# A change to a kernel

A Trainium2 kernel in raw Bass. Each change is traced through the code before it is run; then its result is given, and at the end why.

## The inputs

From the reference program:

~~~python
D_MODEL = 1024
BATCH = 1
SEQ = 512
DEPTH = 1
HEAD_DIM = 64
ATT_GROUPS = ((128, 1), (512, 4), (2048, 16))
HEADS_PER_GROUP = 4
N_ATT_HEADS = HEADS_PER_GROUP * len(ATT_GROUPS)
ATT_WIDTH = N_ATT_HEADS * HEAD_DIM
ATT_MERGED = HEADS_PER_GROUP * HEAD_DIM
BLK = 128
POOL_WINDOWS = (2, 4, 8, 16)
POOL_GROUP_WIDTH = 3 * D_MODEL // 16
POOL_WIDTH = POOL_GROUP_WIDTH * len(POOL_WINDOWS)
D_FF = 4 * D_MODEL
N_IN = 3 * ATT_WIDTH + POOL_WIDTH + 2 * D_MODEL
NORM_EPS = 1e-6
ALIBI_MAX_BIAS = 8.0
RET_W = 3 * D_MODEL // 8
RET_HEADS = RET_W // HEAD_DIM
HGRN_W = 3 * D_MODEL // 8
HGRN_HEADS = HGRN_W // HEAD_DIM
HGRN_DK = HEAD_DIM
GLA_W = D_MODEL // 4
GLA_HEADS = GLA_W // HEAD_DIM
GLA_DK = HEAD_DIM // 2
GLA_QK = GLA_HEADS * GLA_DK
GLA_GATE_RANK = 16
GLA_TAU = 16.0
D_MIX = RET_W + HGRN_W + GLA_W
CHUNK = 64
ROPE_BASE = 10000.0
EPS = 1e-6
F_MIN = 1e-30
N_GROUPS = 4
EXPERTS_PER_GROUP = 8
N_EXPERTS = N_GROUPS * EXPERTS_PER_GROUP
TOP_K_INNER = 2
N_MOD = 6
def setup_inputs(seed=0):
    out = dict(first_inputs(seed))
    for name, value in second_inputs(seed + 1).items():
        if name != "x":
            out[name + "_2"] = value
    return out
def setup_inputs(seed=0):
    import zlib
    import numpy as np
    out = dict(_drawn_inputs(seed))
    spreads = {}
    factors = {'norm_mix_g': 3.695,
     'norm_mlp_g': 2.948,
     'norm_mix_2': 6.343,
     'norm_ffn_2': 4.684,
     'ret_norm_2': 8.0,
     'hgrn_norm_2': 8.0,
     'gla_ba_2': 7.512,
     'gla_norm_2': 8.0,
     'router_group_b_2': 35.589,
     'router_expert_b_2': 22.605,
     'norm_final_2': 8.824}
    for name, (base, spread) in spreads.items():
        noise = np.random.default_rng([zlib.crc32(name.encode()), seed]).standard_normal(out[name].shape)
        drawn = base * np.exp(spread * noise) if base else spread * noise
        out[name] = jnp.asarray(drawn.astype(out[name].dtype))
    for name, factor in factors.items():
        out[name] = (out[name] * factor).astype(out[name].dtype)
    return out
~~~

## The kernel

This version passes the check below. Parts that the changes do not touch are left out, as marked.

~~~python
import numpy as np
import concourse.bass as bass
from concourse import mybir
from contextlib import ExitStack
F32 = mybir.dt.float32
F32R = mybir.dt.float32r
I32 = mybir.dt.int32
U32 = mybir.dt.uint32
ACT = mybir.ActivationFunctionType
ALU = mybir.AluOpType
AX = mybir.AxisListType
P = 128
S = 512
D = 1024
NC = S // P
KD = D // P
EPS = 1e-6
UNIT = 2048
NU_A, NU_V, NU_B, NU_C, NU_D, NU_E, NU_F, NU_G = 3, 1, 6, 2, 1, 13, 4, 32
# ... lines 20 to 27 left out
H0 = G0 + NU_G
NU_H, NU_I, NU_J, NU_K = 4, 4, 8, 4
I0 = H0 + NU_H
# ... lines 31 to 57 left out
HALF = D // 2
KP = 6
def build(nc, t):
    ctx = ExitStack()
    with ctx:
# ... lines 63 to 71 left out
        VH = es("v_high", [P, KD, S], F32R)
        VL = es("v_low", [P, KD, S], F32R)
        UH = es("u_high", [P, KD, S], F32R)
        UL = es("u_low", [P, KD, S], F32R)
# ... lines 76 to 80 left out
        X = sb("x", [P, NC, D])
        IDN = sb("ident", [P, P])
        COLS = sb("cols", [P, 72])
# ... lines 84 to 89 left out
        PS = ctx.enter_context(nc.psum_tensor("ps", [P, 8, 512], F32))
# ... lines 91 to 117 left out
        ACC = ar(9216, 6144)
# ... lines 119 to 122 left out
        MROW = ar(7168, 1024).rearrange("p (x n) -> p x n", x=2)
# ... lines 124 to 155 left out
        WR, WRA, WRB = [ar(o, 288).rearrange("p (k n) -> p k n", k=KD) for o in (15872, 16160, 16896)]
# ... lines 157 to 161 left out
        XTR = EXPF[:, 20480:22528].rearrange("p (b k n) -> p b k n", b=2, k=KD)
# ... lines 163 to 217 left out
        norm_sq, norm_rs, norm_xn, norm_tr, norm_ft, norm_hi, norm_lo = [
# ... lines 219 to 228 left out
        def norm_act(act, j, ks, gain=None):
            for k in ks:
                act.wait_ge(norm_tr, KD * j + k + 1)
                src = PS[:, norm_bank(j, k), :]
                if gain is not None:
                    act.activation(UH[:, k, :], src, ACT.Copy, scale=COLS[:, gain + k:gain + k + 1]).then_inc(norm_hi, 1)
                else:
                    act.activation(UH[:, k, :], src, ACT.Identity, scale=MODC[:, 8 + k:9 + k], bias=MODC[:, k:k + 1]).then_inc(norm_hi, 1)
        RS_MIX = 4 * NC
        def norm_pool_chunk(pool, j, c):
            pool.wait_ge(norm_sq, NC * j + c + 1)
            pool.tensor_scalar(SS[:, c:c + 1], SS[:, c:c + 1], 1.0 / D, EPS, ALU.mult, ALU.add).then_inc(norm_rs, 1)
            pool.wait_ge(norm_rs, 2 * (NC * j + c) + 1)
            pool.tensor_tensor(SS[:, 4 + c:5 + c], SS[:, c:c + 1], COLS[:, 60:61], ALU.pow).then_inc(norm_rs, 1)
        def norm_pe_chunks(pe, j):
            for c in range(NC):
                pe.wait_ge(norm_xn, NC * j + c + 1)
                for k in range(KD):
# ... lines 247 to 257 left out
        def norm_dve(dve, j, gain=None):
            for k in range(KD):
                dve.wait_ge(norm_hi, KD * j + k + 1)
                src, hi = PS[:, norm_bank(j, k), :], UH[:, k, :].bitcast(F32)
                if gain is not None:
                    dve.scalar_tensor_tensor(UL[:, k, :], src, COLS[:, gain + k:gain + k + 1], hi, ALU.mult, ALU.subtract).then_inc(norm_lo, 1)
                else:
                    dve.scalar_tensor_tensor(FT[:, k % 2, :], src, MODC[:, 8 + k:9 + k], hi, ALU.mult, ALU.subtract).then_inc(norm_ft, 1)
                    dve.wait_ge(norm_ft, k + 1)
                    dve.tensor_scalar(UL[:, k, :], FT[:, k % 2, :], MODC[:, k:k + 1], None, ALU.add).then_inc(norm_lo, 1)
        def split_hi(act, base, i, s):
# ... lines 269 to 271 left out
            act.activation(WH[:, 1 - s, :], RAW[:, 1 - s, :], ACT.Copy).then_inc(hi_ready, 1)
# ... lines 273 to 289 left out
        def feature(pe, slot, m, mw, width, src, bank, rows=P, kc=KD, norm=None):
            for k in range(kc):
                if norm is not None:
                    pe.wait_ge(norm_lo, KD * norm + k + 1)
                last = three(pe, PS[0:mw, bank, :], wpair(slot, k * width + m * mw, mw, rows),
                             (src[0][0:rows, k, :], src[1][0:rows, k, :]), k == 0, k == kc - 1)
            return last
        def tokens(pe, slot, src, ks, bank, chunk, start, stop, between=None):
            for c in range(NC):
                if between is not None and c == NC - 1:
                    between()
                for k in range(4):
                    last = three(pe, PS[:, bank + c, :], (src[0][:, ks + k, P * c:P * c + P], src[1][:, ks + k, P * c:P * c + P]),
# ... lines 303 to 326 left out
        relu_d, sq_d, hid_hi, hid_lo, mo_chunk, mo_add = [sem(x) for x in (
            "relu_done", "square_done", "hid_hi", "hid_lo", "mo_chunk", "mo_add")]
# ... lines 329 to 332 left out
        mod_mm, mod_d, mrow_out = [sem(x) for x in ("mod_mm", "mod_copied", "mod_row_out")]
# ... lines 334 to 384 left out
        def total(p, lev, right):
            n, at = 512 >> lev, 512 - (1024 >> lev)
            x = gated(p)[2] if lev == 0 else TOT[:, min(p, 3), at:at + n]
            return x.rearrange("p (n two) -> p n two", two=2)[:, :, right:right + 1].broadcast_to([P, n // 2, 1 << lev])
# ... lines 389 to 401 left out
        def exps(n):
            return sum(2 * len(steps[m][2]) for m in range(n))
        pieces = ((0, 0, P, 0), (1, 0, 64, 0), (1, 64, P, 1), (2, 0, P, 1), (3, 0, P, 2), (4, 0, 64, 2), (4, 64, P, 3), (5, 0, P, 3))
        def pool_sum(a, r0, r1, g):
            return PODD[r0:r1, a - 1, :] if g % 2 else PEVEN[r0:r1, a, :]
        def st_col(g, q, hh):
            return (24, 32, 40)[g] + 2 * q + hh
        NCONST, NLATE = 2, 3
        @block.sync
        def _(sp):
            sp.dma_start(X[:, 0, :], t["x"][:, 0, :]).then_inc(chunk_in[0], 16)
            sp.dma_start(COLS[:, :], t["cols"]).then_inc(const_in, 16)
            sp.dma_start(X[:, 2, :], t["x"][:, 2, :]).then_inc(chunk_in[2], 16)
            sp.dma_start(IDN[:, :], t["ident"]).then_inc(const_in, 16)
            for s in range(2):
                sp.dma_start(RAW[:, s, :], t["w"][s, :, :]).then_inc(loaded[s], 16)
            sp.dma_start(PINV, t["pool_inv"]).then_inc(late_in, 16)
            sp.dma_start(BIAS, t["bias"]).then_inc(late_in, 16)
            sp.dma_start(ONESB[:, :], t["ones_block"]).then_inc(late_in, 16)
            def stream(base, i, s):
                sp.wait_ge(hi_ready, 2 * i + base + s + 1)
                sp.wait_ge(lo_ready, 2 * i + base + s + 1)
                sp.dma_start(RAW[:, s, :], t["w"][bass.ds(2 * i + base + s + 2, 1), :, :].rearrange("o p n -> p (o n)")).then_inc(loaded[s], 16)
            with sp.Fori(0, (G0 - 2) // 2) as i:
                for s in range(2):
                    stream(0, i, s)
            def mlp(gi):
                for s in range(8):
                    stream(G0 - 2, 4 * gi + s // 2, s % 2)
                    if s < 6:
                        if first(gi) and s < 2:
                            sp.wait_ge(acc_init, 1)
                        else:
                            sp.wait_ge(ada_d, 6 * gi + s - 1)
                        sp.dma_start(ADA[:, s % 2, :], t["w_ada"][bass.ds(6 * gi + s, 1), :, :].rearrange("o p n -> p (o n)")).then_inc(ada_in[s % 2], 16)
            peeled(sp, 4, mlp)
            for n in range(H0, K0):
                stream(0, (n - 2) // 2, n % 2)
                if n == H0:
                    sp.wait_ge(ada_d, 24)
                    sp.dma_start(TRG[:, 0, :].bitcast(I32), t["positions"].partition_broadcast(P)).then_inc(pos_in, 16)
                    sp.wait_ge(mod_mm, 3)
                    sp.dma_start(PERM, t["perm"]).then_inc(pos_in, 16)
                    sp.wait_ge(mod_d, 4)
                    sp.dma_start(t["mod_row"][0, :].rearrange("(x j n) -> j x n", x=2, j=4), MROW[0:P:32, :, :]).then_inc(mrow_out, 16)
            stream(0, (K0 - 2) // 2, 0)
            stream(0, (K0 - 2) // 2, 1)
            sp.wait_ge(ga_mm, 1)
            for j in range(3):
                if j == 2:
                    sp.dma_start(MASK, t["masks"].bitcast(U32)).then_inc(mask_in, 16)
                    sp.wait_ge(ret_a, 4)
                for hh in range(2):
                    sp.dma_start(DT[:, j % 2, hh, :], t["decay"][2 * j + hh, :, :]).then_inc(d_in[j % 2], 16)
            stream(0, K0 // 2, 0)
            def expert_part(b, part, signal):
                w = slice(UNIT * part, UNIT * part + UNIT)
                sp.dma_start(SLOTS[b][:, w], t["w_exp"][b, :, w]).then_inc(signal[b], 16)
            sp.wait_ge(ret_a, 12)
            expert_part(5, 2, dn_in)
            sp.wait_ge(ret_o, 3)
            sp.wait_ge(mrow_out, 16)
            sp.dma_start(GMB, t["mod_row"][0, 0:D].partition_broadcast(P)).then_inc(gm_in, 16)
            sp.wait_ge(pass_o, 3)
            expert_part(1, 1, gu_in)
            stream(0, K0 // 2, 1)
            sp.wait_ge(lvl_s, STEP[1, 8] + 1)
            expert_part(1, 2, dn_in)
            sp.wait_ge(lvl_q, decayed(2, 7))
            sp.wait_ge(lvl_k, behind(2, 7))
            expert_part(6, 2, dn_in)
            sp.wait_ge(hn_lo, 6)
            expert_part(0, 2, dn_in)
            sp.wait_ge(hn_lo, 8)
            def expert_weights(b):
                slot, e = place(b) % RING, t["w_exp"][b, :, :]
                before = place(b) - RING
                if before == OVER_AT:
                    sp.wait_ge(over_step, STEPS * n + 10)
                    before = None
                elif before > OVER_AT:
                    before -= 1
                if b >= RING and before is not None:
# ... lines 485 to 491 left out
            for r, cols in ((1, MODC[:, 0:8]), (2, MODC[:, 8:16])):
                sp.dma_start(cols, t["mod_row"][0, D * r:D * r + D].rearrange("(k p) -> p k", p=P), allow_slow_non_contiguous=True).then_inc(moe_in, 16)
# ... lines 494 to 497 left out
            for h in range(2):
                sp.dma_start(GH[64 * h:64 * h + 64, :], t["mod_row"][0, 3 * D + HALF * h:3 * D + HALF * h + HALF].partition_broadcast(64)).then_inc(moe_in, 16)
# ... lines 500 to 547 left out
        def pt_copy(act, n):
# ... lines 549 to 552 left out
            act.activation(PTB[:, n % 2, 0:nb, :], PS[:, 2:4, :].rearrange("p b (c n) -> p (b c) n", c=4)[:, 0:nb, :],
                           ACT.Copy).then_inc(att_p, 1)
        def pair_out(act, n):
            g, q, cs = steps[n]
            if cs[-1] == NC - 1:
                act.wait_ge(att_o, n + 1)
                src = PS[:, 4 + pair_of(n) % 2, :]
                dst = OT[:, q, g, :]
                if g:
                    src = src.rearrange("p (r i) -> p r i", r=4)
                    dst = dst.rearrange("p (i r) -> p r i", r=4)
                act.activation(dst, src, ACT.Copy).then_inc(att_c, 1)
        @block.scalar
        def _(act):
# ... lines 567 to 571 left out
            act.activation(WH[:, 0, :], RAW[:, 0, :], ACT.Copy).then_inc(hi_ready, 1)
            norm_act(act, 0, range(KD), 0)
            def clear_y(i):
                if i == 0:
                    act.wait_ge(xg_zero, 1)
                act.dma_start(t["y"][2 * P * i:2 * P * i + 2 * P, :].rearrange("(p a) n -> p a n", a=2), ZERO.unsqueeze(1).broadcast_to([P, 2, D])).then_inc(stored, 16)
            for n in range(A0, V0):
                split_hi(act, 0, n // 2, n % 2)
                act.wait_ge(unit_done, n + 1)
                act.activation(PZ[:, 2 * n:2 * n + 2, :], PS[:, 2 * (n % 2):2 * (n % 2) + 2, :], ACT.Copy).then_inc(z_out, 1)
# ... lines 582 to 585 left out
            act.activation(VT[:, :, 0:256], PS[:, 2:4, :].rearrange("p b (c n) -> p (b c) n", c=2), ACT.Copy).then_inc(z_out, 1)
            for n in range(B0, C0):
# ... lines 588 to 590 left out
                if j % 3 == 0:
                    act.activation(QK[:, 2 * j:2 * j + 2, :], PS[:, b:b + 2, :], ACT.Copy).then_inc(z_out, 1)
                else:
                    act.activation(QK[:, 2 * j:2 * j + 2, :].rearrange("p a (r i) -> p a r i", r=4),
                                   PS[:, b:b + 2, :].rearrange("p a (i r) -> p a r i", r=4), ACT.Copy).then_inc(z_out, 1)
            for n in range(C0, D0):
                split_hi(act, 0, n // 2, n % 2)
                if n == C0:
                    act.wait_ge(pooled, 1 + len(pieces))
                    act.activation(VH[:, 0:KP, :], PZ, ACT.Copy).then_inc(pool_hi, 1)
            act.wait_ge(unit_done, D0)
            for c in (0, 2):
                act.activation(VT[:, c:c + 2, 256:768], PS[:, 4 + c:6 + c, :], ACT.Copy).then_inc(z_out, 1)
            hi(act, E0)
            for a in range(KP):
                act.wait_ge(mix_mm, 1) if a < 3 else act.wait_ge(unit_done, E0)
                act.activation(VH[:, a, :], PS[:, a, :], ACT.Copy, scale=COLS[:, 8 + a:9 + a]).then_inc(mix_out, 1)
            def gate_copy(tile):
# ... lines 609 to 612 left out
                act.activation(STAGE[:, tile % 4, :], PS[:, 6 + m, :], ACT.Copy).then_inc(gate_cp, 1)
# ... lines 614 to 643 left out
            def att_high(q):
                act.wait_ge(at_d, q + 1)
                act.activation(ATH[:, q, :], OT[:, q, 0, :], ACT.Copy).then_inc(at_hi, 1)
            def branch_high(k):
                act.wait_ge(mg_d if k < 2 else t2_d, 1 if k < 2 else 2 * (k // 2) + 1)
                act.activation(UH[:, k, :], MG[:, k, :], ACT.Copy).then_inc(mg_hi, 1)
# ... lines 650 to 654 left out
                gate_sigmoid(1, j)
            hi(act, E0 + 11)
            att_high(1)
            hi(act, E0 + 12)
            act.activation(CA[:, :], COLS[:, 24:32], ACT.Sigmoid).then_inc(c_act, 1)
            hi(act, F0)
            for k in range(4):
                branch_high(k)
            for n in range(F0, G0):
                split_hi(act, 0, n // 2, n % 2)
                if n == F0:
                    for k in range(4, KD):
                        branch_high(k)
            squares(act, 1, wo_add, 4)
            norm_act(act, 1, range(KD), 16)
            def mlp(gi):
                for s in range(8):
                    split_hi(act, G0, 4 * gi + s // 2, s % 2)
                    if s < 4:
                        act.wait_ge(unit_done, 8 * gi + G0 + s + 1)
                        act.activation(RL[:, s % 2, :, :], PS[:, 2 * (s % 2):2 * (s % 2) + 2, :], ACT.Relu).then_inc(relu_d, 1)
                        act.wait_ge(sq_d, 4 * gi + s + 1)
                        act.activation(VH[:, 2 * s:2 * s + 2, :], SQ[:, s % 2, :, :], ACT.Copy).then_inc(hid_hi, 1)
                    if final(gi) and s >= 6:
                        half_squares(s - 6)
            def half_squares(h):
                cols = slice(HALF * h, HALF * h + HALF)
                for c in range(NC):
                    act.wait_ge(mo_add, 25 + 4 * h + c)
                    if h or c >= 2:
                        act.wait_ge(br_sq, 8 * h + 2 * c - 3)
                    act.activation(SQO[:, c % 2, :], X[:, c, cols], ACT.Square, scale=D ** -0.5, accum_out=BN[:, h, c:c + 1]).then_inc(br_sq, 1)
                    act.wait_ge(gain_d, 4 * h + c + 1)
                    if h or c >= 2:
                        act.wait_ge(br_sq, 8 * h + 2 * c - 2)
                    act.activation(SQO[:, 2 + c % 2, :], XN[:, c, cols], ACT.Square, scale=D ** -0.5, accum_out=BN[:, 2 + h, c:c + 1]).then_inc(br_sq, 1)
            with act.Fori(0, 3) as gi:
                mlp(gi)
# ... lines 693 to 707 stand in the diff
                    act.wait_ge(trig, 2)
                    act.activation(SINS, TRG[:, 2, :], ACT.Sin, scale=COLS[:, 53:54]).then_inc(trig, 1)
                    act.activation(COS, TRG[:, 3, :], ACT.Sin).then_inc(trig, 1)
                if n % 2:
                    h = (n - H0) // 2
                    act.wait_ge(unit_done, n + 1)
                    for c in (0, 2):
                        act.activation(V2[:, c:c + 2, HALF * h:HALF * h + HALF], PS[:, 4 * h + c:4 * h + c + 2, :], ACT.Copy).then_inc(z2_out, 1)
            act.wait_ge(trig, 4)
            for n in range(I0, J0):
                split_hi(act, 0, n // 2, n % 2)
                act.wait_ge(unit_done, n + 1)
                if n >= I0 + 2:
                    act.wait_ge(g2_out, n - I0 - 1)
                act.activation(SG[:, n % 2, :, :], PS[:, 2 * (n % 2):2 * (n % 2) + 2, :], ACT.Sigmoid).then_inc(gsig, 1)
            for n in range(J0, J0 + 3):
                split_hi(act, 0, n // 2, n % 2)
                act.wait_ge(unit_done, n + 1)
                j = n - J0
                act.activation(RQK[:, 2 * j:2 * j + 2, :], PS[:, 2 * (n % 2):2 * (n % 2) + 2, :], ACT.Copy).then_inc(z2_out, 1)
            for n in range(J0 + 3, J0 + 6):
                split_hi(act, 0, n // 2, n % 2)
                act.wait_ge(unit_done, n + 1)
                j = n - J0 - 3
                act.wait_ge(g2_out, 4)
                if j == 2:
                    act.wait_ge(hf_d, 3)
                act.activation(SG[:, n % 2, :, :], PS[:, 2 * (n % 2):2 * (n % 2) + 2, :], ACT.Sigmoid).then_inc(hsig, 1)
                if j == 2:
                    act.wait_ge(perm_mm, 6)
                act.activation(HK[:, j, :], PS[:, 2 * (n % 2) + 1, :], ACT.Sigmoid, scale=-1.0).then_inc(hsig, 1)
            n = J0 + 6
            split_hi(act, 0, n // 2, n % 2)
            act.wait_ge(unit_done, n + 1)
            act.activation(GQ, PS[:, 0, :], ACT.Copy, scale=float(np.float32(32.0 ** -0.5))).then_inc(z2_out, 1)
            act.activation(GK, PS[:, 1, :], ACT.Copy).then_inc(z2_out, 1)
            n = J0 + 7
            split_hi(act, 0, n // 2, n % 2)
            act.wait_ge(ga_mm, 1)
            act.wait_ge(rope_d, 6)
            act.activation(GA, PS[0:16, 6, :], ACT.Copy).then_inc(z2_out, 1)
            act.wait_ge(unit_done, n + 1)
            act.wait_ge(hf_d, 9)
            act.activation(GT[:, 0, :], PS[:, 7, :], ACT.Identity, bias=COLS[:, 51:52]).then_inc(ga_f, 1)
# ... lines 752 to 759 left out
            def evict(i):
# ... lines 761 to 763 left out
                act.activation(OB, PS[:, 6, :], ACT.Copy).then_inc(hn_sq, 1)
                act.activation(SQT, PS[:, 6, :], ACT.Square).then_inc(hn_sq, 1)
            def root(i):
                act.wait_ge(hn_mm, 2 * i + 1)
                act.activation(RD, PS[:, 7, 0:S:64], ACT.Sqrt, bias=COLS[:, 58:59]).then_inc(hn_rt, 1)
            def high(i):
                act.wait_ge(hn_d, 3 * i + 3)
                act.activation(VH[:, TILE[i], :], G2[:, TILE[i], :], ACT.Copy).then_inc(hn_hi, 1)
# ... lines 772 to 775 left out
            def far_scores(s):
                p, lev = ORDER[s]
                act.wait_ge(lvl_s, s + 1)
                if lev == 7:
                    act.activation(off_scores(p).rearrange("p h (x t) -> p h x t", t=P)[:, :, 0:6:5, :], score_banks(s)[:, :, 0:256].rearrange("p h (x t) -> p h x t", x=2), ACT.Copy).then_inc(lvl_b, 1)
                else:
                    act.activation(off_scores(p)[:, :, 128:640], score_banks(s), ACT.Copy).then_inc(lvl_b, 1)
# ... lines 783 to 802 left out
            def x_first(c):
# ... lines 804 to 806 left out
                act.activation(XTR[:, c % 2, 0:4, :], PS[:, 2 * (c % 2), :].rearrange("p (k n) -> p k n", k=4), ACT.Copy).then_inc(xr_a, 1)
            def square(c):
                act.wait_ge(wo2_add, 5 + c)
                act.activation(H2[:, c, :], X[:, c, :], ACT.Square, scale=D ** -0.5, accum_out=SS[:, c:c + 1]).then_inc(norm_sq, 1)
            def h2_row(c):
                act.wait_ge(norm_rs, RS_MIX + 2 * c + 2)
                act.activation(H2[:, c, :], X[:, c, :], ACT.Copy, scale=SS[:, 4 + c:5 + c]).then_inc(h2_d, 1)
# ... lines 814 to 825 left out
            act.activation(XTR[:, 1, 4:8, :], PS[:, 3, :].rearrange("p (k n) -> p k n", k=4), ACT.Copy).then_inc(xr_a, 1)
# ... lines 827 to 844 left out
            for c in range(NC):
                act.wait_ge(xr_tr, NC + c + 1)
                act.activation(YW[:, c, :].rearrange("p (h n) -> p h n", h=2), PS[:, SUM_BANK[c]:SUM_BANK[c] + 2, :], ACT.Square, scale=D ** -0.5, accum_out=SS[:, c:c + 1]).then_inc(norm_sq, 1)
                act.wait_ge(norm_sq, NC * 3 + c + 1)
                act.activation(SS[:, 4 + c:5 + c], SS[:, c:c + 1], ACT.Sqrt, bias=COLS[:, 58:59]).then_inc(norm_rs, 1)
        @block.vector
        def _(dve):
# ... lines 852 to 873 left out
            for a in range(KP):
                dve.wait_ge(mix_out, a + 1)
                dve.scalar_tensor_tensor(VL[:, a, :], PS[:, a, :], COLS[:, 8 + a:9 + a], VH[:, a, :].bitcast(F32),
# ... lines 877 to 880 left out
            for n, (g, q, cs) in enumerate(steps):
# ... lines 882 to 884 left out
                if g == 0:
# ... lines 886 to 891 left out
                    else:
                        for hh in range(2):
                            last = dve.scalar_tensor_tensor(sums[:, hh, :, :], PS[:, hh, :].rearrange("p (c k) -> p c k", c=2), 0.125,
                                                            tab[:, hh, :].unsqueeze(1).broadcast_to([P, 2, 256]), ALU.mult, ALU.add)
                            link.inc(last)
                        link.wait()
                else:
# ... lines 899 to 901 left out
                    for hh in range(2):
                        last = dve.scalar_tensor_tensor(sums[:, hh, :, :], PS[:, hh, :].rearrange("p (c k) -> p c k", c=4), 0.125,
                                                        tab[:, hh, :].unsqueeze(1).broadcast_to([P, NC, P]), ALU.mult, ALU.add)
# ... lines 905 to 924 left out
            dve.tensor_tensor(WT, TOP.unsqueeze(2).broadcast_to(every), minus_max, ALU.subtract).then_inc(stat, 1)
# ... lines 926 to 929 left out
            dve.tensor_tensor(WT, WT, NORM.unsqueeze(2).broadcast_to(every), ALU.mult).then_inc(stat, 1)
# ... lines 931 to 982 left out
            for n in range(F0, G0):
                split_lo(dve, 0, n // 2, n % 2)
                if n == F0:
                    for k in range(4, KD):
                        branch_low(k)
                if n % 2:
                    h = (n - F0) // 2
                    for c in range(NC):
# ... lines 991 to 994 left out
                        xs = X[:, c, HALF * h:HALF * h + HALF]
# ... lines 996 to 999 left out
            dve.tensor_tensor(CA[:, :], CA[:, :], COLS[:, 24:32], ALU.mult).then_inc(c_act, 1)
# ... lines 1001 to 1003 left out
            def mlp(gi):
                for s in range(8):
# ... lines 1006 to 1012 left out
                    if s < 6:
# ... lines 1014 to 1018 left out
                        part = ACC[:, UNIT * (s % 3):UNIT * (s % 3) + UNIT]
                        dve.scalar_tensor_tensor(part, ADA[:, s % 2, :], CA[:, bass.ds(2 * gi + s // 3, 1)], part,
                                                 ALU.mult, ALU.add).then_inc(ada_d, 1)
                    if s in (5, 7):
                        h = (s - 5) // 2
                        for c in range(NC):
# ... lines 1025 to 1028 left out
                            xs = X[:, c, HALF * h:HALF * h + HALF]
                            dve.tensor_tensor(xs, xs, PS[:, 4 * (1 - h) + c, :], ALU.add).then_inc(mo_add, 1)
                            if final(gi) and h:
                                gained(1, c)
                                if c:
                                    scaled(c - 1, slice(0, D))
# ... lines 1035 to 1038 left out
            def gained(h, c):
                cols = slice(HALF * h, HALF * h + HALF)
                dve.wait_ge(mo_add, 25 + 4 * h + c)
# ... lines 1042 to 1046 left out
            scaled(3, slice(0, HALF))
            scaled(3, slice(HALF, D))
            dve.wait_ge(mod_mm, 1)
            dve.tensor_copy(MODC[:, 0:8], PS[:, 0, 0:8]).then_inc(mod_d, 1)
            dve.scalar_tensor_tensor(MODC[:, 8:16], PS[:, 0, 8:16], 1.0, COLS[:, 43:51], ALU.add, ALU.mult).then_inc(mod_d, 1)
            dve.wait_ge(mod_d, 2)
            norm_dve(dve, 2)
            link(dve.tensor_tensor(LBS[:, 0:3], COLS[:, 32:35], COLS[:, 32:35], ALU.subtract))
# ... lines 1055 to 1059 left out
            def angles():
                dve.wait_ge(pos_in, 32)
                link(dve.tensor_copy(TRG[:, 1, :], TRG[:, 0, :].bitcast(I32)))
                link(dve.tensor_scalar(TRG[:, 1, :], TRG[:, 1, :], COLS[:, 52:53], None, ALU.mult))
# ... lines 1064 to 1080 left out
            for n in range(H0, J0 + 3):
                split_lo(dve, 0, n // 2, n % 2)
                if n == H0:
                    final_normed()
                    angles()
                elif n == H0 + 1:
                    lower_bounds()
                if I0 <= n < J0:
# ... lines 1089 to 1091 left out
                    for m in range(2):
                        tile = 2 * (n - I0) + m
                        ins = dve.scalar_tensor_tensor(G2[:, tile, :], PS[:, 2 * (n % 2) + m, :], COLS[:, 35 + tile:36 + tile],
# ... lines 1095 to 1119 left out
            def retention(j):
# ... lines 1121 to 1125 left out
                dve.tensor_tensor(near, PS[:, 0:2, :].rearrange("p h (c s) -> p h c s", c=4), decay[:, :, 0:P].unsqueeze(2).broadcast_to([P, 2, 4, P]), ALU.mult).then_inc(ret_a, 1)
# ... lines 1127 to 1150 left out
            def near_scores(s):
                p, lev = ORDER[s]
                if lev < 0:
# ... lines 1154 to 1157 left out
                    dst, src = diag_scores(p).rearrange("p (i s) -> p i s", i=8), score_banks(s).rearrange("p h n -> p (h n)").rearrange("p (i s) -> p i s", i=8)
                    own = MASK[:, 0, :].unsqueeze(1).broadcast_to([P, 8, P])
                else:
# ... lines 1161 to 1163 left out
                    src = score_banks(s).rearrange("p h n -> p (h n)").rearrange("p (i n two m) -> p i n two m", i=8, two=2, m=m)[:, :, :, 1, :]
                    own = halves(MASK[:, lev + 1, :], lev)[:, :, 1, :].unsqueeze(1).broadcast_to([P, 8, 64 // m, m])
                dve.copy_predicated(dst, own, src).then_inc(lvl_a, 1)
# ... lines 1167 to 1181 left out
            def gated_out(x):
# ... lines 1183 to 1189 left out
                dve.tensor_tensor(TMPK[:, x % 2, :], PS[:, x, :], GMB[:, HALF * h:HALF * h + HALF], ALU.mult).then_inc(wo2_t, 1)
            def added(c):
                dve.wait_ge(wo2_t, 5 + c)
                xs = X[:, c, HALF:D]
# ... lines 1194 to 1199 left out
            def router_weights():
# ... lines 1201 to 1204 left out
                link(dve.scalar_tensor_tensor(A, A, 1.0, COLS[:, 64:72], ALU.add, ALU.mult))
                dve.tensor_tensor(WRA, WR, A.unsqueeze(2).broadcast_to([P, KD, N_LOG]), ALU.mult).then_inc(wr, 1)
                link(dve.tensor_tensor(WRB, WR, B.unsqueeze(2).broadcast_to([P, KD, N_LOG]), ALU.mult))
                dve.tensor_reduce(BWR, WRB.rearrange("p k n -> p n k"), AX.X, ALU.add).then_inc(wr, 1)
            def choose(c0):
# ... lines 1210 to 1222 left out
                dve.tensor_tensor(RS[:, 0:4, cs].rearrange("p g c -> p c g"), GPAD[:, cs, 0:4], GTOP[:, cs, 0:1].broadcast_to([P, 2, 4]), ALU.subtract).then_inc(rt_arg, 1)
                link.wait()
                link(dve.tensor_copy(RS[:, 10, cs], GTI[:, cs, 0]))
                link(dve.tensor_tensor(OHG[:, cs, :], IOTA[:, 0:4].unsqueeze(1).broadcast_to([P, 2, 4]), RS[:, 10, cs].unsqueeze(2).broadcast_to([P, 2, 4]), ALU.is_equal))
                link(dve.tensor_tensor(EIG[:, cs, :, :], LGE[:, cs, :].rearrange("p c (g e) -> p c g e", g=4), OHG[:, cs, :].unsqueeze(3).broadcast_to([P, 2, 4, 8]), ALU.mult))
# ... lines 1228 to 1236 left out
                link(dve.scalar_tensor_tensor(KIDX[:, cs, :], RS[:, 10, cs].unsqueeze(2).broadcast_to([P, 2, 2]), 8.0, KIDX[:, cs, :], ALU.mult, ALU.add))
                chosen = OH.rearrange("p (c k) e -> p c k e", k=2)
                link(dve.tensor_tensor(chosen[:, cs, :, :], IOTA[:, 0:N_EXP].unsqueeze(1).unsqueeze(1).broadcast_to([P, 2, 2, N_EXP]),
                                       KIDX[:, cs, :].unsqueeze(3).broadcast_to([P, 2, 2, N_EXP]), ALU.is_equal))
# ... lines 1241 to 1264 left out
            link.inc(dve.tensor_tensor(BHOT, OH.unsqueeze(2).broadcast_to([P, 8, 2, N_EXP]), TOKC.unsqueeze(3).broadcast_to([P, 8, 2, N_EXP]), ALU.mult))
            dve.wait_ge(route_mm, 1)
            pos = PS[:, 1, 0:160].rearrange("p (c e) -> p c e", e=N_EXP)
            link(dve.tensor_tensor(SLX.rearrange("p (c k) e -> p c k e", k=2), OH.rearrange("p (c k) e -> p c k e", k=2),
                                   pos[:, 0:NC, :].unsqueeze(2).broadcast_to([P, NC, 2, N_EXP]), ALU.mult))
            link(dve.tensor_reduce(SLOT, SLX, AX.X, ALU.add))
            dve.tensor_tensor(JHOT, IOTA.unsqueeze(1).broadcast_to([P, 8, BLOCK]), SLOT.unsqueeze(2).broadcast_to([P, 8, BLOCK]), ALU.is_equal).then_inc(jb_d, 1)
# ... lines 1272 to 1279 left out
            dve.tensor_tensor(SLX, OH, weight.broadcast_to([P, 8, N_EXP]), ALU.mult).then_inc(jb_d, 1)
            dve.wait_ge(route_mm, 2)
            dve.tensor_scalar(IDXG[:, 0:N_EXP], PS[:, 0, 0:N_EXP], COLS[:, 54:55], None, ALU.add).then_inc(idx_d, 1)
            dve.tensor_scalar(IDXS[:, 0:N_EXP], PS[:, 0, N_EXP:2 * N_EXP], COLS[:, 54:55], None, ALU.add).then_inc(idx_d, 1)
# ... lines 1284 to 1286 left out
            def over_counts():
                link(dve.tensor_tensor(NBC, POS[:, NC, :].unsqueeze(2).broadcast_to([P, N_EXP, 7]), T64[:, 1:8].unsqueeze(1).broadcast_to([P, N_EXP, 7]), ALU.is_gt))
# ... lines 1289 to 1296 left out
            def over_experts():
                end = ENDB[:, 32:64]
                link(dve.tensor_tensor(ECMP, end[0:1, :].unsqueeze(1).broadcast_to([1, 20, N_EXP]), IOTA[0:1, 0:20].unsqueeze(2).broadcast_to([1, 20, N_EXP]), ALU.is_le))
# ... lines 1300 to 1303 left out
            def over_slots():
                first_block = ENDA[:, 32:64]
                link(dve.tensor_tensor(SLX, OH, first_block.unsqueeze(1).broadcast_to([P, 8, N_EXP]), ALU.mult))
                link.inc(dve.tensor_reduce(STS, SLX, AX.X, ALU.add))
                link(dve.tensor_tensor(GE, SLOT.unsqueeze(2).broadcast_to([P, 8, 7]), T64[:, 1:8].unsqueeze(1).broadcast_to([P, 8, 7]), ALU.is_ge))
# ... lines 1309 to 1314 left out
            def over_onehots():
                link.inc(dve.tensor_tensor(JHOT, IOTA.unsqueeze(1).broadcast_to([P, 8, BLOCK]), SJ.unsqueeze(2).broadcast_to([P, 8, BLOCK]), ALU.is_equal))
                link(dve.tensor_tensor(BONE, IOTA[:, 0:20].unsqueeze(1).broadcast_to([P, 8, 20]), BO.unsqueeze(2).broadcast_to([P, 8, 20]), ALU.is_equal))
                link.inc(dve.tensor_tensor(BHOTO[:, :, 0:2, :], BONE.unsqueeze(2).broadcast_to([P, 8, 2, 20]), TOKC.unsqueeze(3).broadcast_to([P, 8, 2, 20]), ALU.mult))
                dve.tensor_tensor(BHOTO[:, :, 2, :], BONE, weight.broadcast_to([P, 8, 20]), ALU.mult).then_inc(jb_d, 1)
            def over_indices():
                dve.wait_ge(route_mm, 4)
                dve.tensor_scalar(IDXG[:, 32:52], PS[:, 7, 64:84], COLS[:, 54:55], None, ALU.add).then_inc(idx_d, 1)
                dve.tensor_scalar(IDXS[:, 32:52], PS[:, 7, 84:104], COLS[:, 54:55], None, ALU.add).then_inc(idx_d, 1)
                link(dve.tensor_copy(WS[:, 32:52], PS[:, 7, 104:124]))
            spread = [MODC[:, 8 * i:8 * i + 8].rearrange("p (h c) -> p c h", h=2).unsqueeze(3).broadcast_to([P, 4, 2, BLOCK]) for i in range(2)]
# ... lines 1326 to 1409 left out
        def _(pool):
# ... lines 1411 to 1456 left out
            pool.memset(ACC, 0.0).then_inc(acc_init, 1)
            pool.wait_ge(acc_init, 1)
            pool.dma_start(ACC[0:1, :], t["b_ada"]).then_inc(b_in, 16)
# ... lines 1460 to 1466 left out
            for c in range(NC):
# ... lines 1468 to 1473 left out
                pool.tensor_tensor(rs, total_, COLS[:, 60:61], ALU.pow).then_inc(br_rs, 1)
            pool.tensor_tensor(BN[:, 9, :], BN[:, 4, :], COLS[:, 60:64], ALU.pow).then_inc(br_rs, 1)
# ... lines 1476 to 1522 left out
            for c in range(NC):
                pool.wait_ge(wo2_t, c + 1)
                xs = X[:, c, 0:HALF]
                pool.tensor_tensor(xs, xs, TMPK[:, c % 2, :], ALU.add).then_inc(wo2_add, 1)
            def rstd(x):
# ... lines 1528 to 1531 left out
                pool.tensor_tensor(SS[:, 4 + c:5 + c], SS[:, c:c + 1], COLS[:, 60:61], ALU.pow).then_inc(norm_rs, 1)
# ... lines 1533 to 1586 left out
        def _(pe):
# ... lines 1588 to 1598 left out
            for c in range(NC):
                for k in range(KD):
                    tok = slice(P * c, P * c + P)
                    last = three(pe, PS[:, 2 + c // 2, 256 * (c % 2):256 * (c % 2) + 256], (UH[:, k, tok], UL[:, k, tok]),
                                 wpair(V0 % 2, 256 * k, 256), k == 0, k == KD - 1)
# ... lines 1604 to 1611 left out
            for n in range(C0, D0):
                unit_is_in(pe, n)
                for c in range(NC):
                    for k in range(4):
                        kk = 4 * (n - C0) + k
                        last = three(pe, PS[:, 4 + c, :], (UH[:, kk, c:S:4], UL[:, kk, c:S:4]), wpair(n % 2, 512 * k, 512), kk == 0, kk == KD - 1)
# ... lines 1618 to 1698 left out
            def weight_rows(q):
                pe.wait_ge(stat, 9)
                pe.wait_ge(at_d, 1) if q else pe.wait_ge(att_c, 6)
                for g in range(3):
                    for hh in range(2):
                        row = 4 * g + 2 * q + hh
                        last = pe.matmul(PS[64 * hh:64 * hh + 64, 3 + g, :], IDN[:, row:row + 1].broadcast_to([P, 64]), WROW,
# ... lines 1706 to 1722 left out
            for m in range(8):
                if m in (2, 6):
                    pe.wait_ge(t1_d, 4 if m == 2 else 3)
                last = feature(pe, n % 2, m, P, D, AT, (2, 0, 4, 6)[m // 2] + m % 2, P, 2)
# ... lines 1727 to 1729 left out
                h, kh = (n - F0) // 2, (n - F0) % 2
                unit_is_in(pe, n)
                pe.wait_ge(mg_lo, 4 * kh + 4)
                tokens(pe, n % 2, U, 4 * kh, 4 * h, wo_chunk, kh == 0, kh == 1)
            norm_pe_chunks(pe, 1)
            def mlp(gi):
                for s in range(8):
                    unit_is_in(pe, 8 * gi + G0 + s)
                    if s < 4:
                        if s >= 2:
                            pe.wait_ge(sq_d, 4 * gi + s - 1)
                        elif not first(gi):
                            pe.wait_ge(mo_add, 8 * gi - 2 + 2 * s)
                        for m in range(2):
                            last = feature(pe, s % 2, m, P, 256, U, 2 * (s % 2) + m, norm=1 if first(gi) and s == 0 and m == 0 else None)
                        last.then_inc(unit_done, 1)
                    else:
                        h, kh = (s - 4) // 2, s % 2
                        pe.wait_ge(hid_lo, 4 * gi + 2 * kh + 2)
                        pe.wait_ge(sq_d, 4 * gi + 4) if h else None
                        tokens(pe, s % 2, V, 4 * kh, 4 * (1 - h), mo_chunk, kh == 0, kh == 1, first_turn if final(gi) and s == 7 else None)
            def turn(c):
                pe.wait_ge(norm_xn, NC * 2 + c + 1)
                if c == 0:
                    pe.wait_ge(mo_add, 28)
                for k in range(4):
                    last = pe.transpose(PS[:, 4 + k, P * c:P * c + P], XN[:, c, P * k:P * k + P], IDN[:, :])
                    if c == NC - 1:
                        last.then_inc(norm_tr, 1)
            def first_turn():
                turn(0)
            peeled(pe, 4, mlp, both=True)
            turn(1)
            pe.wait_ge(ada_d, 24)
            pe.wait_ge(mo_add, 29)
            for k in range(16):
                last = pe.matmul(PS[:, 0, k:k + 1], ACC[:, P * k:P * k + P], COLS[:, 59:60], start=True, stop=True)
# ... lines 1767 to 1784 stand in the diff
                    last.then_inc(unit_done, 1)
                pe.wait_ge(norm_xn, NC * 3 + 1)
# ... lines 1787 to 1792 stand in the diff
                    if n >= I0:
                        pe.wait_ge(z2_out, n - I0 + 1)
                elif n < J0 + 2:
                    pe.wait_ge(g2_out, n - I0 - 1)
                elif n < J0 + 5:
                    pe.wait_ge(z2_out, 4 + n - J0 - 1)
                if n >= J0 + 5:
                    pe.wait_ge(hq_d, n - J0 - 4)
                    pe.wait_ge(hsig, 2 * (n - J0 - 4))
# ... lines 1802 to 1807 stand in the diff
                                pe.wait_ge(norm_lo, KD * 2 + kk + 1)
                            tok = slice(P * c, P * c + P)
                            last = three(pe, PS[:, 4 * h + c, :], (UH[:, kk, tok], UL[:, kk, tok]), wpair(n % 2, 512 * k, 512), kk == 0, kk == KD - 1)
                else:
                    for m in range(2):
                        last = feature(pe, n % 2, m, P, 256, U, 2 * (n % 2) + m)
                last.then_inc(unit_done, 1)
                if n == J0 + 3:
                    pe.wait_ge(z2_out, 7)
                    pe.wait_ge(pos_in, 32)
                    for a in range(6):
                        if a >= 4:
                            pe.wait_ge(rope_s, a - 3)
                        pe.matmul(PS[:, 4 + a % 4, :], PERM, RQK[:, a, :], start=True, stop=True).then_inc(perm_mm, 1)
            n = J0 + 6
            unit_is_in(pe, n)
            pe.wait_ge(hq_d, 2)
            pe.wait_ge(hsig, 4)
            for m in range(2):
                last = feature(pe, 0, m, P, 256, U, m)
            last.then_inc(unit_done, 1)
            n = J0 + 7
            unit_is_in(pe, n)
            pe.wait_ge(hq_d, 3)
            pe.wait_ge(hsig, 6)
            feature(pe, 1, 0, 16, 16, U, 6).then_inc(ga_mm, 1)
            def mean_square(tile):
                pe.wait_ge(late_in, 16 * NLATE)
                pe.wait_ge(hn_sq, 2 * tile + 2)
                for c in range(NC):
                    last = pe.matmul(PS[:, 7, P * c:P * c + P], SQT[:, P * c:P * c + P], ONESB[:, :], start=True, stop=True)
                last.then_inc(hn_mm, 1)
            def spread_root(tile):
                pe.wait_ge(hn_d, 3 * tile + 1)
                for c in range(NC):
                    for hh in range(2):
                        last = pe.matmul(PS[64 * hh:64 * hh + 64, 7, P * c:P * c + P], RD[:, 2 * c + hh:2 * c + hh + 1].broadcast_to([P, 64]), IDN[:, :], start=True, stop=True)
                last.then_inc(hn_mm, 1)
# ... lines 1846 to 2010 left out
            def router_x(c):
# ... lines 2012 to 2015 left out
                for k in range(KD):
                    last = pe.transpose(PS[:, 2 * (c % 2) + k // 4, P * (k % 4):P * (k % 4) + P], X[:, c, k * P:(k + 1) * P], IDN[:, :])
                last.then_inc(xr_tr, 1)
            def router_logits(c):
                pe.wait_ge(xr_a, c + 1 if c < 3 else 5)
                pe.wait_ge(xr_d, min(c + 1, 3))
                for k in range(KD):
                    last = pe.matmul(PS[:, 4 + c, 0:N_LOG], XTR[:, c % 2, k, :], WRA[:, k, :], start=k == 0, stop=k == KD - 1)
# ... lines 2024 to 2041 left out
            for c in range(NC):
                last = pe.matmul(PS[:, 1, N_EXP * (c + 1):160].rearrange("p (c e) -> p c e", e=N_EXP), ONES,
                                 OHS[:, c, :].unsqueeze(1).broadcast_to([P, NC - c, N_EXP]), start=False, stop=c == NC - 1)
# ... lines 2045 to 2068 left out
            def gate_up(b, slot, x, bank, count):
                pe.wait_ge(xt_cp, 2 * b + 2)
                pe.wait_ge(gu_in[slot], count)
                for k in range(KD):
                    h, c = k // 4, k % 4
                    for g in range(2):
                        last = pe.matmul(PS[BLOCK * g:BLOCK * g + BLOCK, bank, 0:256], XT[:, x, P * c + BLOCK * h:P * c + BLOCK * h + BLOCK],
                                         SLOTS[slot][:, HALF * k + 256 * g:HALF * k + 256 * g + 256], start=k == 0, stop=k == KD - 1)
# ... lines 2077 to 2080 left out
            def down(b, slot, x, count):
# ... lines 2082 to 2085 left out
                for k in range(2):
                    for g in range(2):
                        w = 2 * UNIT + D * k + HALF * g
                        last = pe.matmul(PS[BLOCK * g:BLOCK * g + BLOCK, 5 + x, :], HT[:, x, BLOCK * k:BLOCK * k + BLOCK],
                                         SLOTS[slot][:, w:w + HALF], start=k == 0, stop=k == 1)
# ... lines 2091 to 2097 left out
            def overflow():
# ... lines 2099 to 2101 left out
                with pe.Fori(0, n) as j:
# ... lines 2103 to 2108 left out
                    for k in range(KD):
                        h, c = k // 4, k % 4
                        for g in range(2):
                            last = pe.matmul(PS[BLOCK * g:BLOCK * g + BLOCK, 1, 0:256], XT[:, 1, P * c + BLOCK * h:P * c + BLOCK * h + BLOCK],
                                             SLOTS[OVER_SLOT][:, HALF * k + 256 * g:HALF * k + 256 * g + 256], start=k == 0, stop=k == KD - 1)
# ... lines 2114 to 2117 left out
                    for k in range(2):
                        for g in range(2):
                            w = 2 * UNIT + D * k + HALF * g
                            last = pe.matmul(PS[BLOCK * g:BLOCK * g + BLOCK, 5, :], HT[:, 0, BLOCK * k:BLOCK * k + BLOCK],
                                             SLOTS[OVER_SLOT][:, w:w + HALF], start=k == 0, stop=k == 1)
# ... lines 2123 to 2144 left out
            def sum_rows(c):
                pe.wait_ge(fin_x, c + 1)
                for h in range(2):
                    last = pe.matmul(PS[:, SUM_BANK[c] + h, :], IDN[:, :], X[:, c, HALF * h:HALF * h + HALF], start=False, stop=True)
# ... lines 2149 to 2177 left out
def _square(w, units, h_cols=HALF):
    for h in range(2):
        for kh in range(2):
            units.append(_unit(_rows(w[HALF * kh:HALF * kh + HALF], HALF * h, HALF)))
def _weight_units(t):
# ... lines 2183 to 2189 left out
    for kh in range(2):
        u.append(_unit(_rows(w[HALF * kh:HALF * kh + HALF], 1792, HALF)))
# ... lines 2192 to 2203 left out
    u.append(_unit(_rows(t["w_att_out"][0], 0, D)))
    _square(t["w_out"][0], u)
    for g in range(4):
        for s in range(4):
            u.append(_unit(_rows(t["w_mlp_in"][0], D * g + 256 * s, 256)))
        _square(t["w_mlp_out"][0][D * g:D * g + D], u)
# ... lines 2210 to 2225 left out
def _expert_units(t):
    rows = []
    for e in range(N_EXP):
        gate, up = t["expert_w_gate_2"][0, e], t["expert_w_up_2"][0, e]
        gate_up = np.concatenate([gate[:, :P], up[:, :P], gate[:, P:], up[:, P:]], 1)
        rows.append(np.concatenate([_unit(_rows(gate_up[:HALF], 0, HALF)), _unit(_rows(gate_up[HALF:], 0, HALF)),
                                    _unit(_rows(t["expert_w_down_2"][0, e], 0, D))], 1))
# ... lines 2233 to 2303 left out
def kernel(**inputs):
# ... lines 2305 to 2308 left out
    data["x"] = np.ascontiguousarray(t["x"][0].reshape(NC, P, D).transpose(1, 0, 2))
# ... lines 2310 to 2312 left out
    data["w_ada"] = np.ascontiguousarray(t["w_ada_2"][0].reshape(KD, P, 3, UNIT).transpose(0, 2, 1, 3).reshape(3 * KD, P, UNIT))
# ... lines 2314 to 2318 left out
    data["w_router"] = np.ascontiguousarray(_rows(router, 0, N_LOG).reshape(P, KD, N_LOG))
# ... lines 2320 to 2325 left out
    aps["mod_row"] = nc.dram_tensor("mod_row", [1, 4 * D], F32, kind="Internal").ap()
    aps["gates"] = nc.dram_tensor("gates", [2, P, 8, S], F32, kind="Internal").ap()
    aps["h2"] = nc.dram_tensor("h2", [S, D], F32, kind="Internal").ap()
    aps["y"] = nc.dram_tensor("y", [2 * S, D], F32, kind="Internal").ap()
    aps["out"] = nc.dram_tensor("out", [1, S, D], F32, kind="ExternalOutput").ap()
# ... lines 2331 to 2333 left out
~~~

## The check

Each version is built for the chip and then run in the instruction-level simulator with its race detector on. The run must end, and the outputs must be finite and agree with the reference within bounds. A version can fail by a data race, a semaphore race, a deadlock, NaN or inf, wrong values, a read of memory that it has not written, or a refusal by the build. The simulator fills memory that was never written with NaN and refuses most reads of bytes that still belong to an earlier tile.

## Change 1, to the kernel above

~~~diff
--- before.py
+++ after.py
@@ -693,15 +693,14 @@
             mlp(3)
             def mod_rows(x):
                 act.wait_ge(mod_mm, x + 2)
-                act.activation(MROW[:, x, :], PS[:, 1 + x, :], ACT.Copy).then_inc(mod_d, 1)
+                act.activation(MROW[:, x, :], PS[:, 4 + x, :], ACT.Copy).then_inc(mod_d, 1)
             act.wait_ge(mod_d, 2)
-            norm_act(act, 2, range(3))
-            mod_rows(0)
-            norm_act(act, 2, (3,))
-            mod_rows(1)
-            norm_act(act, 2, range(4, KD))
+            norm_act(act, 2, range(KD))
             for n in range(H0, I0):
                 split_hi(act, 0, n // 2, n % 2)
+                if n == H0:
+                    mod_rows(0)
+                    mod_rows(1)
                 if n == H0 + 1:
                     act.wait_ge(lb, 1)
                     act.activation(LBS[:, 3:6], LBS[:, 0:3], ACT.Exp).then_inc(lb, 1)
@@ -1767,18 +1766,12 @@
             last.then_inc(mod_mm, 1)
             turn(2)
             turn(3)
-            for x in range(2):
-                pe.wait_ge(mo_add, 30 + x)
-                for j in range(4):
-                    src = 2 * D + HALF * (4 * x + j)
-                    last = pe.matmul(PS[32 * j:32 * j + 32, 1 + x, :], COLS[:, 59:60].broadcast_to([P, 32]), ACC[:, src:src + HALF], start=True, stop=True)
-                last.then_inc(mod_mm, 1)
             unit_is_in(pe, H0)
             for k in range(4):
                 pe.wait_ge(norm_lo, KD * 2 + k + 1)
                 for c in (0, 3, 1, 2):
                     if k == 0:
-                        pe.wait_ge(mod_d, 2) if c == 0 else pe.wait_ge(mo_add, 32) if c == 3 else pe.wait_ge(mod_d, 2 + c)
+                        pe.wait_ge(mod_d, 2) if c == 0 else pe.wait_ge(mo_add, 29 + c)
                     tok = slice(P * c, P * c + P)
                     last = three(pe, PS[:, c, :], (UH[:, k, tok], UL[:, k, tok]), wpair(H0 % 2, 512 * k, 512), k == 0, False)
                 if k == 3:
@@ -1787,6 +1780,12 @@
                 for c in range(NC):
                     last = pe.transpose(PS[:, 4 + k, P * c:P * c + P], XN[:, c, P * (4 + k):P * (4 + k) + P], IDN[:, :])
                 last.then_inc(norm_tr, 1)
+            for x in range(2):
+                pe.wait_ge(norm_lo, KD * 2 + 5 + x)
+                for j in range(4):
+                    src = 2 * D + HALF * (4 * x + j)
+                    last = pe.matmul(PS[32 * j:32 * j + 32, 4 + x, :], COLS[:, 59:60].broadcast_to([P, 32]), ACC[:, src:src + HALF], start=True, stop=True)
+                last.then_inc(mod_mm, 1)
             for n in range(H0 + 1, J0 + 6):
                 unit_is_in(pe, n)
                 if n < I0 + 2:
@@ -1802,6 +1801,8 @@
                 if n < I0:
                     h, kh = (n - H0) // 2, (n - H0) % 2
                     for c in range(NC):
+                        if n == H0 + 2 and c < 2:
+                            pe.wait_ge(mod_d, 3 + c)
                         for k in range(4):
                             kk = 4 * kh + k
                             if h == 0 and c == 0:
~~~

### Trace

1. Hunks in order.
- ACT `mod_rows`: the source changes from `PS[:, 1 + x, :]` (banks 1, 2) to `PS[:, 4 + x, :]` (banks 4, 5). Destination `MROW[:, x, :]` and the `mod_d` increment stay.
- ACT order: `norm_act(act, 2, ...)` becomes one run over 8 k. `mod_rows(0)` and `mod_rows(1)` move into the `n == H0` trip, after `split_hi(act, 0, n // 2, n % 2)`.
- PE: the 8 row matmuls and their waits `mo_add` 30 and 31 leave the place before `unit_is_in(pe, H0)`.
- PE, unit H0, k == 0: waits for banks 1 and 2 change from `mod_d` 3, 4 to `mo_add` 30, 31. Bank 3 keeps 32.
- PE: the row matmuls come back after the second transposes, into banks 4 and 5, behind `norm_lo` 21 and 22.
- PE, unit H0+2: new waits `mod_d` 3 and 4 before c = 0 and 1.

2. Unit numbers. With 3, 1, 6, 2, 1, 13, 4 and 32 units, A0=0, V0=3, B0=4, C0=10, D0=12, E0=13, F0=26, G0=30, H0=62. H0 is even, so unit 62 uses slot 0 and unit 63 uses slot 1.

3. Banks 1 to 3 at unit 62. The h = 1 output adds read `PS[:, 4 * (1 - h) + c, :]`, which is bank c. `gained` waits `mo_add` 25 + 4h + c, so the last h = 1 adds are 29, 30, 31 and 32. The new `29 + c` gives 30 for bank 1, 31 for bank 2 and 32 for bank 3, each exactly the add that empties that bank. The old row matmuls no longer use banks 1 and 2, so dropping `mod_d` 3, 4 there loses nothing. Bank 0 is read by DVE into `MODC`, with `mod_d` reaching 2, which PE still awaits.

4. Do the row matmuls overwrite live norm data in banks 4 and 5? The second transposes write tile 4+k into bank 4+k. DVE reads tile 4 from bank 4 after ACT's `norm_hi`, then increments `norm_lo` to 16 + 5 = 21. PE awaits 21 for x = 0 and 22 for x = 1 (tile 5, bank 5). DVE awaited `norm_hi` for the same tile before its read, so ACT's read is covered too. The banks are free.

5. Row operands. `ACC[:, 2048:6144]` is complete, since PE awaited `ada_d` 24 before the first `mod_mm`. SP writes `PERM` only after `mod_mm` 3, which still follows both row groups. The ACT write of `V2` waits for `unit_done` 64, later on PE than these matmuls. TensorE matmuls complete in program order according to the Trainium skill's TensorE page. The output partitions 32j to 32j+32 are one column tile each, as before. What `final_normed` writes is in lines left out.

6. Bank reuse by unit 64 (h = 1): it writes bank 4 for c = 0 and bank 5 for c = 1. The new waits `mod_d` 3 and 4 follow ACT's copies of banks 4 and 5. Banks 6 and 7 hold tiles 6 and 7, and unit 63 has `norm_lo` waits up to tile 7 at c = 0. Bank order holds.

7. Does the later place of `mod_rows` starve anyone who waits on `mod_d`? SP does, in its loop `for n in range(H0, K0)`. The trip n = 62 runs
- `stream(0, 30, 0)`, whose unit index is 2·30 + 0 + 0 + 2 = 62;
- `sp.wait_ge(ada_d, 24)` and the TRG load;
- `sp.wait_ge(mod_mm, 3)` and the PERM load;
- `sp.wait_ge(mod_d, 4)` and the `mod_row` store.
Only then does the trip n = 63 run `stream(0, 30, 1)`, index 60 + 0 + 1 + 2 = 63. The load of unit 63 into `RAW[:, 1, :]` is therefore issued after SP sees `mod_d` 4.

8. Was unit 63 loaded by an earlier stream? The last MLP trip, gi = 3 and s = 7, is `stream(28, 15, 1)`: index 30 + 28 + 1 + 2 = 61. That is H0 − 1. Unit 62 comes from the n = 62 trip, and nothing before trip n = 63 loads 63.

9. Which unit does ACT's `split_hi` consume at n = 62? Its body ends in `act.activation(WH[:, 1 - s, :], RAW[:, 1 - s, :], ACT.Copy)`. Unit 0 is converted on its own before the loops (`WH[:, 0, :]` from `RAW[:, 0, :]`), and n = 0 then converts slot 1, unit 1. So call n converts unit n + 1. In the MLP, gi = 3, s = 7 (n = 61) converts unit 62. At n = 62, s = 0, it converts slot 1, unit 63. The stream's condition `hi_ready` ≥ 2i + base + s + 1 agrees: loading 62 needs 61 conversions, units 0 to 60.

10. The wait for `loaded` sits in lines 269 to 271, which are left out. The conversion must be held for the load of its unit, since SP's DMA and ACT have no other ordering, and `loaded[s]` is the increment each load carries. The hold at n = 62 thus needs the slot 1 load of unit 63.

11. Following the circle with values. After `norm_act(act, 2, range(KD))`, ACT enters `split_hi` for unit 63 and waits for that load. SP stands at `sp.wait_ge(mod_d, 4)`. The increments of `mod_d` are two from DVE (the `MODC` writes) and two from `mod_rows`. ACT has run neither copy, so `mod_d` stands at 2. Both `mod_rows` calls lie behind the blocked `split_hi` in ACT's in-order stream.

12. Could another engine break it? PE finishes unit 62 and the row matmuls, bringing `mod_mm` to 3, so SP passes that wait, then PE stops at `unit_is_in(pe, 63)`. DVE's `split_lo` at 62 needs the same unit 63. No other shown increment of `mod_d` exists. In the earlier order `mod_rows` ran before the first `split_hi` of this loop, so `mod_d` reached 4 without unit 63, and SP went on.

13. Weighing. Banks 1 to 5 and the threshold changes hold up. The fault is the circle ACT `split_hi`(63) → SP load of unit 63 → `mod_d` 4 → ACT `mod_rows`. It does not depend on timing, so every schedule should stop here, before any later output is produced. The forecast is a deadlock.

Verdict before the run: it deadlocks (chance of passing: 3 in 100).

### Result

The version deadlocked.

~~~text
DeadlockException: Deadlock detected!
simulate(): machine quiescent with 12 timeline(s) still parked — deadlock:
  Core 0: ACT waits for SP, SP waits for ACT.
  The program has branches, so an instruction said to be still to come may never run.
  Core 0: ACT is stuck at I-1184 (EventSemaphore, just before kernel.py:272): loaded1 (Sem101) is 496 and must be >= 512. SP I-290 (DMACopy, kernel.py:424) would add 16, but comes 2 instructions after I-287, where SP is stuck; 17 more instructions would add to it.
  Core 0: SP is stuck at I-287 (DMACopy, kernel.py:446): mod_copied (Sem167) is 2 and must be >= 4. ACT I-1187 (Activation, kernel.py:696) would add 1, but comes 2 instructions after I-1184, where ACT is stuck; 1 more instruction would add to it.
  Core 0: DVE is stuck at I-2165 (TensorTensor, kernel.py:275): hi_ready (Sem102) is 63 and must be >= 64. ACT I-1185 (Activation,
~~~

## Trying a fix

Step 11 found this circle. ACT at line 272 has `loaded1` 496, needs 512 for unit 63; SP at line 446 has `mod_copied` 2, needs 4. Both `mod_rows` calls must precede `split_hi` at `n == H0`; moving only SP's store would release DVE's `final_normed` early.

~~~diff
--- before.py
+++ after.py
@@ -697,9 +697,8 @@
             act.wait_ge(mod_d, 2)
             norm_act(act, 2, range(KD))
+            mod_rows(0)
+            mod_rows(1)
             for n in range(H0, I0):
                 split_hi(act, 0, n // 2, n % 2)
-                if n == H0:
-                    mod_rows(0)
-                    mod_rows(1)
                 if n == H0 + 1:
                     act.wait_ge(lb, 1)
~~~

PE reaches `mod_mm` 3 with unit 62 and `norm_lo` 22 alone, so ACT raises `mod_d` to 4 and SP loads unit 63. DVE's `split_lo` at 62 needs `hi_ready` 64, so `final_normed` still follows both copies. The late matmuls keep reading `ACC` longer; a left-out Pool or DVE write there could race. No printed line shows one, so a pass is likely. Chance of passing: 85 in 100.

The patched version passed the check.

The run confirms that the circle is gone, a cure, though not run on a chip. It gives up the row copies' place behind `split_hi`. "must precede" is false: SP's `mod_d` wait and store could instead follow the load of unit 63. That this releases `final_normed` too early is a guess at left-out lines. PE's waits inside unit 62 for `mod_d` 2 and `mo_add` 30 to 32 add no need for unit 63: the DVE instructions that raise them stand ahead of `norm_dve(dve, 2)` in its queue.

## Why change 1 failed

The rule, from the code and the message, is that each queue halts at an unmet wait and cannot reach its later increments. Before the change, both `mod_rows` calls stood ahead of this loop's first `split_hi`, which protected SP's wait. A chip would hang as well (not run): the Trainium skill's page on debugging hangs lists an unsatisfiable set of semaphore waits as a cause.

The trace in hindsight. The forecast before the run was right. Step 11 decided it, resting on step 7 (SP's order), step 8 (unit 61 is the last slot 1 load before it) and step 9 (call n converts unit n + 1). Step 10 rested on left-out lines for the `loaded` wait, and the message settles it. Step 12's claim that SP passes `mod_mm` 3 is confirmed, since SP is stuck at the later wait. The bank ordering of step 6 was not exercised in the failing run; the patched version keeps those lines and passes the simulator.

To carry over. When an increment is moved behind a wait, find who waits for that increment, and check that what meets the first wait does not itself stand behind the waiter, on its own queue or through others. Where the data is streamed, count load indices per slot to see which load is missing.
